# A change to a kernel

A Trainium2 kernel in Tile. Each change is traced through the code before it is run; then its result is given, and at the end why.

## The inputs

From the reference program:

~~~python
D_MODEL = 2048
BATCH = 1
SEQ = 256
DEPTH = 2
N_MIXERS = 2
NORM_EPS = 1e-6
S5_GROUP = 16
S5_GROUPS = D_MODEL // S5_GROUP
S5_STATE = 64
S5_CHUNK = 1024
HEAD_DIM = 64
N_HEADS = D_MODEL // HEAD_DIM
KV_HEADS = N_HEADS // 8
GROUP = N_HEADS // KV_HEADS
Q_DIM = N_HEADS * HEAD_DIM
KV_DIM = KV_HEADS * HEAD_DIM
QKV_DIM = Q_DIM + 2 * KV_DIM
WINDOW = 128
ATTN_BLOCK = 128
D_FF = ((8 * D_MODEL // 3 + 255) // 256) * 256
kernel_name = "hybrid_s5_swa_sink_alibi_swiglu"
_drawn_inputs = setup_inputs
def setup_inputs(seed: int = 0) -> dict:
    key = jax.random.key(seed)
    ks = jax.random.split(key, 20)
    n_a = (DEPTH + 1) // 2
    n_b = DEPTH // 2
    nrm = jax.random.normal
    f32 = jnp.float32
    x = nrm(ks[0], (BATCH, SEQ, D_MODEL), f32)
    norm_mix = 1.0 + 0.02 * nrm(ks[1], (DEPTH, D_MODEL), f32)
    s5_a_re = -0.5 * jnp.exp(0.05 * nrm(ks[2], (n_a, S5_GROUPS, S5_STATE), f32))
    s5_a_im = math.pi * jnp.arange(S5_STATE, dtype=f32)[None, None, :] + 0.02 * nrm(ks[3], (n_a, S5_GROUPS, S5_STATE), f32)
    s5_log_step = jax.random.uniform(ks[4], (n_a, S5_GROUPS), f32, minval=math.log(1e-3), maxval=math.log(1e-1))
    s5_b_re = nrm(ks[5], (n_a, S5_GROUPS, S5_STATE, S5_GROUP), f32) * (2 * S5_GROUP) ** -0.5
    s5_b_im = nrm(ks[6], (n_a, S5_GROUPS, S5_STATE, S5_GROUP), f32) * (2 * S5_GROUP) ** -0.5
    s5_c_re = nrm(ks[7], (n_a, S5_GROUPS, S5_GROUP, S5_STATE), f32) * S5_STATE ** -0.5
    s5_c_im = nrm(ks[8], (n_a, S5_GROUPS, S5_GROUP, S5_STATE), f32) * S5_STATE ** -0.5
    s5_d = nrm(ks[9], (n_a, D_MODEL), f32)
    s5_w_glu = nrm(ks[10], (n_a, D_MODEL, 2 * D_MODEL), f32) * D_MODEL ** -0.5
    attn_w_qkv = nrm(ks[11], (n_b, D_MODEL, QKV_DIM), f32) * D_MODEL ** -0.5
    attn_b_qkv = 0.02 * nrm(ks[12], (n_b, QKV_DIM), f32)
    attn_sinks = 0.5 * nrm(ks[13], (n_b, N_HEADS), f32)
    attn_w_o = nrm(ks[14], (n_b, Q_DIM, D_MODEL), f32) * Q_DIM ** -0.5
    norm_ffn = 1.0 + 0.02 * nrm(ks[15], (DEPTH, D_MODEL), f32)
    ffn_w_gate = nrm(ks[16], (DEPTH, D_MODEL, D_FF), f32) * D_MODEL ** -0.5
    ffn_w_up = nrm(ks[17], (DEPTH, D_MODEL, D_FF), f32) * D_MODEL ** -0.5
    ffn_w_down = nrm(ks[18], (DEPTH, D_FF, D_MODEL), f32) * D_FF ** -0.5
    norm_final = 1.0 + 0.02 * nrm(ks[19], (D_MODEL,), f32)
    return {"x": x, "norm_mix": norm_mix, "s5_a_re": s5_a_re, "s5_a_im": s5_a_im,
            "s5_log_step": s5_log_step, "s5_b_re": s5_b_re, "s5_b_im": s5_b_im,
            "s5_c_re": s5_c_re, "s5_c_im": s5_c_im, "s5_d": s5_d, "s5_w_glu": s5_w_glu,
            "attn_w_qkv": attn_w_qkv, "attn_b_qkv": attn_b_qkv, "attn_sinks": attn_sinks,
            "attn_w_o": attn_w_o, "norm_ffn": norm_ffn, "ffn_w_gate": ffn_w_gate,
            "ffn_w_up": ffn_w_up, "ffn_w_down": ffn_w_down, "norm_final": norm_final}
def setup_inputs(seed=0):
    import zlib
    import numpy as np
    out = dict(_drawn_inputs(seed))
    spreads = {}
    factors = {'norm_mix': 4.409,
     's5_a_re': 8.0,
     'attn_b_qkv': 3.699,
     'norm_ffn': 2.814,
     'norm_final': 2.913}
    for name, (base, spread) in spreads.items():
        noise = np.random.default_rng([zlib.crc32(name.encode()), seed]).standard_normal(out[name].shape)
        drawn = base * np.exp(spread * noise) if base else spread * noise
        out[name] = __import__('jax').numpy.asarray(drawn.astype(out[name].dtype))
    for name, factor in factors.items():
        out[name] = (out[name] * factor).astype(out[name].dtype)
    return out
~~~

## The kernel

This version passes the check below. Parts that the changes do not touch are left out, as marked.

~~~python
from contextlib import ExitStack
from functools import partial
import concourse.bass as bass
import concourse.tile as tile
from concourse import mybir
from concourse._compat import with_exitstack
from concourse.masks import make_identity
F32 = mybir.dt.float32
F32R = mybir.dt.float32r
I32 = mybir.dt.int32
AF = mybir.ActivationFunctionType
ALU = mybir.AluOpType
AX = mybir.AxisListType
PSUM = bass.MemoryType.PSUM
P = 128
D = 2048
T = 256
KT = D // P
NCH = D // 512
EPS = 1e-6
FF = 5632
FFC = FF // 512
PAIR_ORDER = (0, 1, 2, 3, 5, 4, 6, 7)
EARLY_SEVEN = ((0, 4), (0, 2, 6))
SEVEN = (0, 2, 3, 4, 6)
G = 128
NS = 64
GC = 16
EARLY = 4
LEAD = 20
L = 4
NK = T // L
PAIRS = G // 2
HEADS = 32
HD = 64
WIN = 128
NEG = -1.0e30
MAGIC = 12582912.0
SIN_C = (-1.66666666e-01, 8.33333097e-03, -1.98408609e-04, 2.75252571e-06, -2.38889893e-08)
COS_C = (-0.5, 4.16666665e-02, -1.38888842e-03, 2.48010396e-05, -2.75246582e-07, 1.99073248e-09)
EXP_C = (1.0, 0.5, 0.16666415, 0.04166635, 0.00837516, 0.00139411)
def bc(ap, axis, n):
    v = ap.unsqueeze(axis)
    shape = list(v.shape)
    shape[axis] = n
    return v.to_broadcast(shape)
@with_exitstack
def kernel_body(
    ctx: ExitStack,
    tc: tile.TileContext,
    x, norm_mix, a_re, a_im, log_step, b_re, b_im, c_re, c_im, d_skip, w_glu,
    w_qkv, b_qkv, sinks, w_o, norm_ffn, w_gate, w_up, w_down, norm_final, out,
):
    nc = tc.nc
    V, S, PL, PE = nc.vector, nc.scalar, nc.gpsimd, nc.tensor
    uid = [0]
    def nm(s):
        uid[0] += 1
        return f"{s}_{uid[0]}"
    x = x[0]
    out = out[0]
    cp = ctx.enter_context(tc.tile_pool(name="cp", bufs=1))
    pp = ctx.enter_context(tc.tile_pool(name="pp", bufs=4))
    wq = ctx.enter_context(tc.tile_pool(name="wq", bufs=2))
    ps = ctx.enter_context(tc.tile_pool(name="ps", bufs=8, space=PSUM))
    def bank(shape, name="ps"):
        return ps.tile(shape, F32, tag="ps", name=nm(name))
    def turned_tile(name):
        return pp.tile([P, 2, 4, T], F32R, tag="b8", name=nm(name))
    def normed_tile(name):
        return wp.tile([P, 2, 4, T], F32R, tag="xt", name=nm(name), bufs=4)
    class Weights:
        def __init__(self):
            self.src, self.raw, self.hl = [], [], []
            self.third = None
            self.pool = None
            self.used = 0
            self.limit = 0
            self.wide = None
        def add(self, *aps, seven=False, wide=False):
            self.src.append((aps, seven, wide))
        def load(self, upto):
            while len(self.raw) < min(upto, len(self.src)):
                i = len(self.raw)
                aps = self.src[i][0]
                if self.src[i][2] and i % 4 > 1 and self.pool:
                    t = self.pool.tile([P, 4, 512], F32, tag="rx", name=nm("rx"), bufs=2)
                else:
                    t = pp.tile([P, 4, 512], F32, tag="raw", name=nm("raw"), bufs=2)
                v = t.rearrange("p (k s) n -> p s k n", s=len(aps))
                for s, ap in enumerate(aps):
                    nc.sync.dma_start(v[:, s], ap.rearrange("(a p) n -> p a n", p=P))
                self.raw.append(t)
        def place(self, i):
            if i in (1, 4):
                return self.third()
            pool, n = (wp, 1) if i % 3 == 1 else (wq, 2)
            return pool.tile([P, 2, 4, 512], F32R, tag="w", name=nm("w"), bufs=n)
        def high(self, i, keep=lambda ins: ins):
            self.load(i + 1)
            w = self.place(i)
            keep(S.activation(w[:, 0], self.raw[i], AF.Copy))
            self.hl.append((w[:, 0], w[:, 1]))
        def low(self, i, keep=lambda ins: ins, e=V):
            hi, lo = self.hl[i]
            keep(e.tensor_tensor(lo, self.raw[i], hi.bitcast(F32), op=ALU.subtract))
        def sevenths(self, i):
# ... lines 108 to 110 left out
            d = self.pool.tile([P, 2, 3, 512], F32R, tag="sd", name=nm("sd"), bufs=1)
            f = self.pool.tile([P, 4, 512], F32, tag="sf", name=nm("sf"), bufs=1)
# ... lines 113 to 121 left out
        def split(self, upto):
            while len(self.hl) < min(upto, len(self.src)):
                i = len(self.hl)
                if self.src[i][1]:
                    self.sevenths(i)
                else:
                    keep = tc.keep_in_program_order if i and self.src[i - 1][1] else lambda ins: ins
                    self.high(i, keep)
                    self.low(i, keep)
        def next(self):
            i = self.used
            self.used += 1
            self.split(min(i + 3, self.limit))
            n = 7 if self.src[min(i + 6, len(self.src) - 1)][2] else 5
            self.load(i + n)
            return self.hl[i]
    W = Weights()
    G_ORDER = [(0, half, q) for qs in ((0, 2), (1, 3)) for half in range(2) for q in qs]
    G_ORDER += [(c, half, q) for c in range(1, NCH) for half in range(2) for q in range(4)]
    for c, half, q in G_ORDER:
        W.add(w_glu[0, 512 * q : 512 * (q + 1), D * half + 512 * c : D * half + 512 * (c + 1)])
    TWO_ORDER = [(n, q) for n in (0, 1) for q in range(3)] + [(0, 3), (1, 3)]
    def sevens(c):
        return EARLY_SEVEN[c] if c < len(EARLY_SEVEN) else SEVEN
    def add_ffn(i):
        def gu(c):
            for p in PAIR_ORDER:
                W.add(*(w[i, 256 * p : 256 * (p + 1), 512 * c : 512 * (c + 1)] for w in (w_up, w_gate)),
                      seven=p in sevens(c), wide=True)
        def down(c):
            for n in range(NCH):
                W.add(w_down[i, 512 * c : 512 * (c + 1), 512 * n : 512 * (n + 1)], wide=True)
        ffn_order(gu, down)
    def ffn_order(gu, down):
        for c in range(FFC):
            gu(c)
            if c > 0:
                down(c - 1)
        down(FFC - 1)
    add_ffn(0)
    for c, q in [((4, 0)[n], q) for n, q in TWO_ORDER] + [(c, q) for c in (1, 2, 3) for q in range(4)]:
        W.add(w_qkv[0, 512 * q : 512 * (q + 1), 512 * c : 512 * (c + 1)])
    O_ORDER = [(n, q) for qs in ((0, 1), (2,), (3,)) for n in (0, 1) for q in qs]
    O_ORDER += [(n, q) for n in (2, 3) for q in range(4)]
    for n, q in O_ORDER:
        W.add(w_o[0, 512 * q : 512 * (q + 1), 512 * n : 512 * (n + 1)])
    add_ffn(1)
    ident = cp.tile([P, P], F32, name="ident")
    make_identity(nc, ident)
    gcol = cp.tile([P, 3, KT], F32, name="gcol")
    cp.tile([P, 16], F32, name="pad")
    left = []
    slots = []
    def s5(early_piece):
        st = ExitStack()
        with st:
            sp = st.enter_context(tc.tile_pool(name="s5", bufs=1))
            pin = tc.keep_in_program_order
            class Ordered:
                def __init__(self, e):
                    self.e, self.on = e, True
                def __getattr__(self, op):
                    f = getattr(self.e, op)
                    return (lambda *a, **k: pin(f(*a, **k))) if self.on else f
            V, S, PL, PE = (Ordered(e) for e in (nc.vector, nc.scalar, nc.gpsimd, nc.tensor))
            def big(shape, name):
                return sp.tile(shape, F32, tag="b8", name=nm(name), bufs=5)
            def lent(shape, name):
                return pp.tile(shape, F32, tag="b8", name=nm(name))
            def rows(g2):
                return slice(g2 * NS, (g2 + 1) * NS)
            Vt = [sp.tile([P, NK, 2, 32], F32, tag=f"V{hf}", name=f"V{hf}") for hf in range(2)]
            W.third = lambda: sp.tile([P, 2, 4, 512], F32R, tag="V0", name=nm("w3"))
            U = sp.tile([P, 4, 16, NK], F32, name="U")
            early = ExitStack()
            ep = early.enter_context(tc.tile_pool(name="s5early", bufs=1))
            are = sp.tile([G, NS], F32, name="are")
            aim = sp.tile([G, NS], F32, name="aim")
            ls = ep.tile([G, 1], F32, name="ls")
            nrow = ep.tile([2, D // 2], F32, name="nrow")
            Bn = ep.tile([G, 3, NS, GC], F32, name="Bn")
            Cn = pp.tile([G, GC, 2, NS], F32, tag="raw", name="Cn", bufs=2)
            xk = wq.tile([P, L, D // 2], F32, tag="w", name="xk", bufs=2)
            xs = wq.tile([P, 2, 16, 2, L, GC], F32, tag="w", name="xs", bufs=2)
# ... lines 206 to 214 left out
            drow = sp.tile([PAIRS, 32], F32, name="drow")
            nc.sync.dma_start(drow, d_skip[0].rearrange("(a b) -> a b", b=32))
            grow = sp.tile([3 * KT, P], F32, name="grow")
            for i, v in enumerate((norm_ffn[0], norm_mix[1], norm_ffn[1])):
                nc.sync.dma_start(grow[i * KT : (i + 1) * KT], v.rearrange("(a p) -> a p", p=P))
            nc.sync.dma_start(Cn[:, :, 0], c_re[0])
            nc.sync.dma_start(Cn[:, :, 1], c_im[0])
            one = sp.tile([P, NK], F32, name="one")
            V.memset(one, 1.0)
            warm = sp.tile([P, 2], F32, name="warm")
            S.activation(warm[:, 0:1], one[:, 0:1], AF.Sqrt)
            sgn = sp.tile([P, 2], F32, name="sgn")
# ... lines 227 to 229 left out
            both = sp.tile([P, NK, 2], F32, name="both")
            for i in range(2):
                V.tensor_tensor(both[:, :, i], ident[:, 0::2], ident[:, 1::2], op=ALU.add)
            sel = sp.tile([2, NK, 2], F32, name="sel")
# ... lines 234 to 236 left out
            shift = sp.tile([P, 3, 2, L, GC], F32, name="shift")
# ... lines 238 to 244 left out
            drows = sp.tile([PAIRS, 2, L, GC], F32, name="drows")
            PL.memset(drows, 0.0)
            S.copy(Bn[:, 2], Bn[:, 0])
            gb = [bank([P, 512], "gb") for _ in range(2)]
            for hf in range(2):
                PE.matmul(gb[hf], sel.rearrange("p k h -> p (k h)"), nrow[:, 512 * hf : 512 * hf + 512],
                          start=True, stop=True)
            V.on = False
            n_small = [0]
            def small(shape, dt=F32):
                n_small[0] += 1
                return ep.tile(shape, dt, name=f"sm{n_small[0]}")
# ... lines 257 to 274 left out
            den, iv, v = (sp.tile(sh, F32, name=f"den{i}") for i in range(3))
            def one_over_square():
                pin(V.tensor_tensor(den, are, are, op=ALU.mult))
                pin(V.tensor_tensor(v, aim, aim, op=ALU.mult))
                V.tensor_tensor(den, den, v, op=ALU.add)
                V.reciprocal(iv, den)
# ... lines 281 to 300 left out
            LP = sp.tile([G, L, 2, NS], F32, name="LP")
# ... lines 302 to 304 left out
            def cmul(o, a, b, n):
                br = bc(b[:, 0, 0], 1, n)
                bi = bc(b[:, 0, 1], 1, n)
                t = ep.tile([G, 2, NS], F32, tag="cm", name=nm("cm"), bufs=2)[:, :n]
                u = ep.tile([G, 2, NS], F32, tag="cm", name=nm("cm"), bufs=2)[:, :n]
                V.tensor_tensor(o[:, :, 0], a[:, :, 0], br, op=ALU.mult)
                V.tensor_tensor(t, a[:, :, 1], bi, op=ALU.mult)
                V.tensor_tensor(o[:, :, 1], a[:, :, 1], br, op=ALU.mult)
                V.tensor_tensor(u, a[:, :, 0], bi, op=ALU.mult)
                V.tensor_tensor(o[:, :, 0], o[:, :, 0], t, op=ALU.subtract)
                V.tensor_tensor(o[:, :, 1], o[:, :, 1], u, op=ALU.add)
            cmul(LP[:, 1:2], LP[:, 0:1], LP[:, 0:1], 1)
            cmul(LP[:, 2:4], LP[:, 0:2], LP[:, 1:2], 2)
            q_ = sp.tile([G, 2, NS], F32, name="q_")
            nr, t, u, w = (sp.tile(sh, F32, name=f"q{i}") for i in range(4))
            V.on = True
            V.tensor_scalar(nr, LP[:, 0, 0], -1.0, None, ALU.add)
            PL.tensor_tensor(u, LP[:, 0, 1], aim, op=ALU.mult)
# ... lines 323 to 329 left out
            ssq = sp.tile([P, L], F32, name="ssq")
            def squares(j):
                S.activation(U[:, j].rearrange("p a k -> p (a k)"), xk[:, j], AF.Square, accum_out=ssq[:, j : j + 1])
            B1, B2 = big([P, G, GC], "B1"), big([P, G, GC], "B2")
            def turned_b(o, i, evict):
                f = 0 if o is B1 else 1
                b = Bn[:, f : f + 2].rearrange("p r s c -> p (r s) c")
                pt = bank([P, 4, G])
                for c in range(4):
                    PE.transpose(pt[:, c], b[:, :, 4 * i + c], ident)
                evict(o[:, :, 4 * i : 4 * i + 4], pt.rearrange("p c g -> p g c"))
            def negated(o, v):
                S.activation(o, v, AF.Copy, scale=sgn[:, 1:2])
# ... lines 343 to 353 left out
            LR, LI = bank([P, 3, G], "LR"), bank([P, 3, G], "LI")
# ... lines 355 to 363 left out
            LRs = sp.tile([P, 3, G], F32, name="LRs")
            S.copy(LRs, LR)
            X = [lent([P, 16, 2, L, GC], "X") for _ in range(4)]
            def of_groups(ap, t):
                return ap.rearrange("p (h f) c -> p h f c", h=2)[:, :, 16 * t : 16 * t + 16]
            def power(ap, t, j):
                return bc(ap[:, 2 - j].rearrange("p (h f) -> p h f", h=2)[:, :, 16 * t : 16 * t + 16], 3, GC)
            def last_token(t):
                S.copy(X[t][:, :, :, 3].rearrange("p (h a) g c -> p h (a g) c", h=2), of_groups(B1, t))
            tmps = []
            def real_parts(t):
                tmps.append(big([P, 3, 2, 16, GC], "tmp"))
                for j in (2, 1, 0):
                    PL.tensor_tensor(tmps[t][:, j], power(LRs, t, j), of_groups(B1, t), op=ALU.mult)
            pas = {}
            def imag(t, j):
                pas[t, j] = bank([P, 2, 16, GC], "pa")
                V.tensor_tensor(pas[t, j], power(LI, t, j), of_groups(B2, t), op=ALU.mult)
            def token(t, j):
                V.tensor_tensor(X[t][:, :, :, j].rearrange("p a g c -> p (a g) c"),
                                pas[t, j].rearrange("p h f c -> p (h f) c"),
                                tmps[t][:, j].rearrange("p h f c -> p (h f) c"), op=ALU.add)
# ... lines 386 to 388 left out
            LPT = sp.tile([P, L, 2, PAIRS], F32, name="LPT")
# ... lines 390 to 396 left out
            r0, rv2, ry2 = (sp.tile([P, L], F32, name=f"r{i}") for i in range(3))
# ... lines 398 to 406 left out
            def scaled(hf, j, t=None):
                a = slice(0, 32) if t is None else slice(16 * t, 16 * t + 16)
                v, w = (o.rearrange("p (a c) -> p a c", c=GC)[:, a]
                        for o in (xk[:, j, 512 * hf : 512 * hf + 512], gb[hf]))
                V.scalar_tensor_tensor(xs[:, hf, :, :, j].rearrange("p a g c -> p (a g) c")[:, a],
                                       v, r0[:, j : j + 1], w, ALU.mult, ALU.mult)
# ... lines 413 to 419 left out
            def tokens(t, b):
                pu = bank([P, 4, NK, 2], "pu")
                for i in range(4):
                    PE.transpose(
                        pu[:, i].rearrange("p k h -> p (k h)"),
                        xs[:, t // 2, 8 * (t % 2) + 4 * b + i].rearrange("p g j c -> p (g j c)"), ident,
                    )
                S.copy(
                    U[:, t].rearrange("p (h a) k -> p h a k", h=2)[:, :, 4 * b : 4 * b + 4],
                    pu.rearrange("p a k h -> p h a k"),
                )
# ... lines 431 to 434 left out
            lp = st.enter_context(tc.tile_pool(name="s5late", bufs=1))
            xt = {}
            def turned_x(t, b):
                px = bank([P, 4, P], "px")
                for i in range(4):
                    PE.transpose(px[:, i], X[t][:, 4 * b + i].rearrange("p g j c -> p (g j c)"), ident)
                xt[t, b] = lp.tile([P, 4, 2, NS], F32, tag="xt", name=nm("xt"), bufs=4)
                S.copy(xt[t, b].rearrange("p a r s -> p a (r s)"), px)
            pvs = {}
            def added(t, b):
                pv = pvs[t, b] = bank([P, 2, 4, NK], "pv")
                for i in range(4):
                    for ri in range(2):
                        for g2 in range(2):
                            r = rows(g2)
                            PE.matmul(pv[r, ri, i], xt[t, b][r, i, ri], U[r, t, 4 * b + i], start=True, stop=True)
            def kept(t, b, copy):
                p0 = 16 * (b // 2) + 8 * (t % 2) + 4 * (b % 2)
                copy(Vt[t // 2][:, 1:, :, p0 : p0 + 4], pvs[t, b].rearrange("p r a k -> p k r a")[:, : NK - 1])
            scan = []
            def scan_tables(hf):
                scan.append(bank([P, 2, 2, 2, 32], "scan"))
                re, im = (LPT[:, 3, ri].rearrange("p (h f a) -> p f h a", h=2, f=2)[:, hf] for ri in range(2))
                for o, v, f in ((0, re, 1.0), (1, re, 1.0), (2, im, 1.0), (3, im, -1.0)):
                    S.mul(scan[hf][:, 0, o // 2, o % 2].rearrange("p (h a) -> p h a", h=2), v, f)
# ... lines 460 to 475 left out
            def lead(n):
                for i in range(n):
                    step(0)
# ... lines 479 to 481 left out
            def imag_and_tokens(t):
                for j in (2, 1):
                    imag(t, j)
                for j in (2, 1):
                    token(t, j)
                imag(t, 0)
                token(t, 0)
# ... lines 489 to 519 left out
            idm = sp.tile([P, GC], F32, name="idm")
# ... lines 521 to 564 left out
            dcol = lp.tile([P, PAIRS], F32, name="dcol")
            S.copy(dcol, pc)
            dd = lp.tile([P, PAIRS, GC], F32, name="dd")
# ... lines 568 to 593 left out
            def first_states(q):
# ... lines 595 to 598 left out
                for ri, l0, l1, op in ((0, lr, li, ALU.add), (1, li, lr, ALU.subtract)):
                    tmp = lp.tile([P, 16, L, GC], F32, tag="tmpT", name=nm("tmpT"))
# ... lines 601 to 622 left out
            def kernels(pks, keep=lambda ins: ins):
                ks = []
                for pk in pks:
                    k = lp.tile([P, 16, GC], F32, tag="k", name=nm("k"), bufs=4)
# ... lines 627 to 637 left out
            M = {}
            def at(pair):
                return pair % 32 // 16, pair % 16 // 8, pair // 32 * 8 + pair % 8
            py = {}
            def own_tokens(q):
                py[q] = [bank([P, 2, 4, L * GC], "py") for _ in range(2)]
                for mm in range(2):
                    for i in range(4):
                        for h in range(2):
                            hf, t2, a = at(16 * q + 8 * mm + 4 * h + i)
                            for g2 in range(2):
                                r = rows(g2)
                                PE.matmul(py[q][g2][h * NK : (h + 1) * NK, mm, i], U[r, 2 * hf + t2, a],
                                          M[hf][r, t2, a].rearrange("p j c -> p (j c)"),
                                          start=mm == 0 and i == 0, stop=False)
            St = {}
            def copied(q, k0, k1):
                a = q // 2 * 16
                return S.copy(St[q][:, :, :, k0:k1], Vt[q % 2][:, k0:k1, :, a : a + 16].rearrange("p k r a -> p r a k"))
            gt = {}
            def outputs(q, mms=(0, 1), keep=lambda ins: ins):
                for mm in mms:
                    for i in range(4):
                        for ri in range(2):
                            for h in range(2):
                                place = 8 * mm + 4 * h + i
                                for g2 in range(2):
                                    r = rows(g2)
                                    keep(PE.matmul(py[q][g2][h * NK : (h + 1) * NK, mm, i], St[q][r, ri, place],
                                                   Tt[q][r, place, ri].rearrange("p j c -> p (j c)"),
                                                   start=False, stop=mm == 1 and i == 3 and ri == 1))
                                    keep = lambda ins: ins
            def activated(q, mm):
                y = lp.tile([P, L, 4, 2, GC], F32, tag="xt", name=nm("y"), bufs=4)
                for g2 in range(2):
                    S.activation(y[:, :, :, g2].rearrange("p j a c -> p a j c"),
                                 py[q][g2][:, mm].rearrange("p a (j c) -> p a j c", j=L), AF.Gelu_apprx_tanh)
                return y
            def turned(m, y, keep):
                pt = bank([P, L, 2, NK], "pt")
                for j in range(L):
                    PE.transpose(pt[:, j].rearrange("p h k -> p (h k)"), y[:, j].rearrange("p a g c -> p (a g c)"),
                                 ident)
                if m // 2 not in gt:
                    gt[m // 2] = turned_tile("gt")
                a0 = 2 * (m % 2)
                hi, lo = (gt[m // 2][:, i, a0 : a0 + 2].rearrange("p h (k j) -> p h k j", j=L) for i in range(2))
                v = pt.rearrange("p j h k -> p h k j")
                keep(S.copy(hi, v))
                keep(V.tensor_tensor(lo, v, hi.bitcast(F32), op=ALU.subtract))
            def split_outputs(q, ys):
                for mm in range(2):
                    turned(2 * q + mm, ys[mm], pin)
            def end(a, b, between=lambda: None):
                outputs(a)
                ya = [activated(a, mm) for mm in range(2)]
                between()
                outputs(b, (0,))
                split_outputs(a, ya)
                outputs(b, (1,), pin)
                yb = [activated(b, mm) for mm in range(2)]
                return lambda: split_outputs(b, yb)
# ... lines 700 to 705 left out
            st0 = wq.tile([P, 2, 2, 16, NK], F32, tag="w", name="St0", bufs=2)
            St[0], St[2] = st0[:, 0], st0[:, 1]
            cuts = [0, 28, 52, 60, NK]
            def copies(qs, k1):
                for q in qs:
                    pin(copied(q, cuts[cuts.index(k1) - 1], k1))
# ... lines 712 to 722 left out
            def more(n):
                for i in range(min(n, NK - 1 - reached[1])):
                    step(1, keep=pin)
            rest = cuts[1:]
            def copies_so_far():
                while rest and rest[0] <= reached[1] + 1:
                    copies((1, 3), rest.pop(0))
# ... lines 730 to 754 left out
    def rms_scale(pool, ssq, shape, keep=lambda ins: ins, between=lambda: None):
        v = pool.tile(shape, F32, tag="rv", name=nm("rv"), bufs=2)
        s = pool.tile(shape, F32, tag="rs", name=nm("rs"), bufs=2)
        y = pool.tile(shape, F32, tag="ry", name=nm("ry"), bufs=2)
        t = pool.tile(shape, F32, tag="rt", name=nm("rt"), bufs=2)
# ... lines 760 to 763 left out
        keep(V.tensor_tensor(t, y, y, op=ALU.mult))
        keep(V.scalar_tensor_tensor(t, t, -0.5, v, ALU.mult, ALU.mult))
        keep(V.scalar_tensor_tensor(y, t, 1.5, y, ALU.add, ALU.mult))
        return y
    def products(acc, xq, w, a, t, first, last, keep=lambda ins: ins, seeded=False):
        x_ = xq[:, :, a, t * P : (t + 1) * P]
        keep(PE.matmul(acc, x_[:, 0], w[0][:, a], start=first, stop=False, skip_group_check=seeded))
        PE.matmul(acc, x_[:, 0], w[1][:, a], start=False, stop=False, skip_group_check=seeded)
        PE.matmul(acc, x_[:, 1], w[0][:, a], start=False, stop=last, skip_group_check=seeded)
    def piece(acc, xq, first, last, late=None, seeded=False):
        w = W.next()
        for a in range(4):
            keep = lambda ins: ins
            if a == 2 and late:
                late()
                keep = tc.keep_in_program_order
            for t in range(2):
                products(acc[t], xq, w, a, t, first and a == 0, last and a == 3, keep, seeded)
    def linear(xt, n_pieces=None, halves=False):
        n_pieces = n_pieces or len(xt)
        acc = [bank([P, 512], "acc") for _ in range(2)]
        if halves:
            ws = [W.next() for _ in range(n_pieces)]
            for t in range(2):
                for q in range(n_pieces):
                    for a in range(4):
                        products(acc[t], xt[q], ws[q], a, t, q == 0 and a == 0, q == n_pieces - 1 and a == 3)
            return acc
        for q in range(n_pieces):
            piece(acc, xt[q], q == 0, q == n_pieces - 1)
            n = -(-len(left) // max(1, n_pieces - 1 - q))
            for _ in range(n):
                left.pop(0)()
            if slots:
                for f in slots.pop(0):
                    f()
        return acc
    def two_linear(xt):
        accs = [[bank([P, 512], "acc") for _ in range(2)] for _ in range(2)]
        for i, (n, q) in enumerate(TWO_ORDER):
            piece(accs[n], xt[q], q == 0, q == 3)
            for _ in range(-(-len(left) // max(1, 6 - i))):
                left.pop(0)()
        return accs
    def block_tile():
        return wp.tile([P, 4, T], F32, tag="bt", name=nm("bt"), bufs=1)
    dp = ctx.enter_context(tc.tile_pool(name="dp", bufs=2, space=bass.MemoryType.DRAM))
    def through_dram(o, v):
        d = dp.tile([4, P, 384], F32, name=nm("pd"), tag="pd")[:, :, : v.shape[2]]
        for t in range(4):
            nc.gpsimd.dma_start(d[t].rearrange("(q k) e -> k q e", q=4), v[32 * t : 32 * t + 32])
        nc.gpsimd.dma_start(o, d.rearrange("t p e -> p t e"))
    def act_tile():
        return wp.tile([P, 2, 512], F32, tag="act", name=nm("act"), bufs=2)
    def moved(src, land):
        v = block_tile()
        V.transpose(v.rearrange("p a t -> p (a t)").rearrange("p (q t a k) -> p t a q k", q=4, t=2, a=4),
                    src.rearrange("p t (a q k) -> p t a q k", a=4, q=4))
        through_dram(land.rearrange("p t c -> p (t c)").rearrange("p (b e) -> p b e", b=4),
                     v.rearrange("p a t -> p (a t)").rearrange("p (q e) -> p q e", q=4))
        return land.rearrange("p t c -> p (t c)").rearrange("p (b t a k) -> p b t a k", b=4, t=2, a=4)
    class Norm:
        def __init__(self, g, blocks=(), through=()):
            self.g, self.blocks, self.through = g, blocks, through
            ssq = wp.tile([P, 32], F32, tag="ssq", name=nm("ssq"), bufs=2)
            self.ssq = ssq[:, : 2 * NCH].rearrange("p (t n) -> p t n", t=2)
            self.xt, self.late = [None] * NCH, []
        def square(self, n, t, junk):
            S.activation(junk[:, t], h[:, n, t], AF.Square, accum_out=self.ssq[:, t, n : n + 1])
        def chunk(self, n, t):
            if t == 0:
                return
            land = act_tile()
            for t in range(2):
                self.square(n, t, land)
            if n in self.blocks:
                o = normed_tile("xT").rearrange("p i a t -> p (i a t)")
                left.extend([lambda: None] * 2 + [partial(self.forms, n, o, moved(h[:, n], land))])
            else:
                left.extend(self.late)
                o = self.xt[n] = normed_tile("xT")
                lv = moved(h[:, n], land)
                def split():
                    gc = gcol[:, self.g, 4 * n : 4 * n + 4]
                    for a in range(4):
                        S.activation(o[:, 0, a].rearrange("p (t b k) -> p b t k", t=2, b=4), lv[:, :, :, a], AF.Copy,
                                     scale=gc[:, a : a + 1])
                        for t in range(2):
                            hi, lo = (o[:, i, a, t * P : t * P + P].rearrange("p (b k) -> p b k", b=4)
                                      for i in range(2))
                            V.scalar_tensor_tensor(lo, lv[:, :, t, a], gc[:, a : a + 1], hi.bitcast(F32),
                                                   ALU.mult, ALU.subtract)
                self.late = [split]
                if n == NCH - 1:
                    left.extend([lambda: None] * 3 + self.late)
        def forms(self, n, o, v):
            gc = gcol[:, self.g, 4 * n : 4 * n + 4]
            self.xt[n] = []
            for j in range(2):
                part = o[:, 1024 * j : 1024 * j + 1024]
                make = self.sums if 2 * n + j in SEVEN else self.plain
                self.xt[n].append(make(n, j, part, v[:, :, :, 2 * j : 2 * j + 2], gc[:, 2 * j : 2 * j + 2]))
        def sums(self, n, j, o, v, gc):
            g0, g1 = gc[:, 0:1], gc[:, 1:2]
            hi = o.rearrange("p (f t) -> p f t", f=8)
            tag, bufs = ("xo", 1) if j else ("xs", 4)
            lo = W.pool.tile([P, 8, P], F32R, tag=tag, name=nm(tag), bufs=bufs)
            f = W.pool.tile([P, 4, 512], F32, tag="u", name=nm("xf"), bufs=1)
# ... lines 872 to 882 left out
            names = ((0, 0), (1, 0), (1, 1), "s1", "s2", "s3", "s4", (0, 1))
            return {x: (hi[:, i], lo[:, i]) for i, x in enumerate(names)}
        def plain(self, n, j, o, v, gc):
            e, xt = o.rearrange("p (i a t) -> p i a t", i=2, a=2), {}
            for a in range(2):
                g = gc[:, a : a + 1]
                S.activation(e[:, 0, a].rearrange("p (t b k) -> p b t k", t=2, b=4), v[:, :, :, a], AF.Copy, scale=g)
                for t in range(2):
                    eh, el = (e[:, i, a, t * P : (t + 1) * P] for i in range(2))
                    eb = [x.rearrange("p (b k) -> p b k", b=4) for x in (eh, el)]
                    V.scalar_tensor_tensor(eb[1], v[:, :, t, a], g, eb[0].bitcast(F32), ALU.mult, ALU.subtract)
                    xt[a, t] = eh, el
            return xt
        def scale(self):
            s = wp.tile([P, 2], F32, tag="ss", name=nm("ss"), bufs=2)
            V.tensor_reduce(s, self.ssq, AX.X, ALU.add)
            return rms_scale(wp, s, [P, 2])
    class Last(Norm):
        def chunk(self, n, t):
            if n == 0 and t == 0:
                self.w = pp.tile([P, D], F32, tag="b8", name="nf")
                nc.scalar.dma_start(self.w, norm_final.unsqueeze(0).to_broadcast([P, D]))
                warm = wp.tile([P, 1], F32, name="warm")
                tc.keep_in_program_order(S.activation(warm, ident[:, 0:1], AF.Sqrt))
            if t == 0:
                self.junk = act_tile()
            self.square(n, t, self.junk)
            hc = h[:, n, t]
            wc = self.w[:, 512 * n : 512 * n + 512]
            if n < NCH - 1:
                V.tensor_tensor(hc, hc, wc, op=ALU.mult)
                return
            s = wp.tile([P, 1], F32, tag="ss", name=nm("ss"), bufs=2)
            V.tensor_reduce(s, self.ssq[:, t], AX.X, ALU.add)
            r = rms_scale(wp, s, [P, 1])
            rows = slice(t * P, (t + 1) * P)
            a, b = h[:, :2, t], h[:, 2:, t]
            o = out[rows].rearrange("p (n c) -> p n c", n=NCH)
            V.tensor_scalar(a, a, r, None, ALU.mult)
            nc.sync.dma_start(o[:, :2], a)
            S.activation(b[:, 0], b[:, 0], AF.Copy, scale=r)
            V.scalar_tensor_tensor(hc, hc, r, wc, ALU.mult, ALU.mult)
            nc.scalar.dma_start(o[:, 2:], b)
    def glu(norm):
        def load_h(c):
            for t in range(2):
                cs = slice(512 * c, 512 * c + 512)
                tc.keep_in_program_order(nc.sync.dma_start(h[:, c, t], x[t * P : (t + 1) * P, cs]))
        for c in range(NCH):
            left.append(partial(load_h, c))
            if c == 0:
                pa, pb = accs
                for _, half, q in G_ORDER[EARLY:8]:
                    piece(accs[half], gt[q], q == 0, q == 3)
                    if left:
                        left.pop(0)()
            else:
                pa = linear(gt)
                pb = linear(gt)
            act = act_tile()
            for t in range(2):
                hc = h[:, c, t]
                sg = act[:, t]
                S.activation(sg, pb[t], AF.Sigmoid)
                V.tensor_tensor(sg, pa[t], sg, op=ALU.mult)
                V.tensor_tensor(hc, hc, sg, op=ALU.add)
                norm.chunk(c, t)
    def pop_left(pieces):
        for _ in range(-(-len(left) // max(1, pieces))):
            left.pop(0)()
    def swiglu(norm, out_norm):
        ht = {}
        r = [None]
        free = []
        def three(acc, x_, w, first, last):
            PE.matmul(acc, x_[0], w[0], start=first, stop=False)
            PE.matmul(acc, x_[0], w[1], start=False, stop=False)
            PE.matmul(acc, x_[1], w[0], start=False, stop=last)
        M = {"m1": ((0, 0), "b11"), "c11": ((1, 0), "b21"), "c12": ("s4", "b22"), "c21": ((1, 1), "t4"),
             "m5": ("s1", "t1"), "m6": ("s2", "t2"), "m7": ("s3", "t3")}
        SUMS_FIRST = ("m6", "m7", "m5", "c21", "m1", "c11", "c12")
        ORDER = ("m1", "c11", "c12", "m6", "m7", "m5", "c21")
        BANKS = ("m1", "c11", "c12", "m6", "m7", "m5", "c21", "c22")
        FREED = ("m1", "m6", "m7", "m5", "c11", "c12", "c21", "c22")
        def gu(c):
            acc = {m: bank([P, 512], "acc") for m in BANKS}
            begun = set()
            us = []
            sv = sevens(c)
            last = [p for p in PAIR_ORDER if p in sv][-1]
            def to(m):
                first = m not in begun
                begun.add(m)
                return acc[m], first
            def sums():
                u = W.pool.tile([P, 4, 512], F32, tag="u", name=nm("u"), bufs=1)
                us.append(u)
                S.copy(u[:, 0], acc["m1"])
                V.tensor_tensor(u[:, 1], u[:, 0], acc["m6"], op=ALU.add)
                V.tensor_tensor(u[:, 2], u[:, 1], acc["m7"], op=ALU.add)
                V.tensor_tensor(u[:, 3], u[:, 2], acc["m5"], op=ALU.add)
                V.tensor_tensor(u[:, 1], u[:, 1], acc["m5"], op=ALU.add)
            for i, p in enumerate(PAIR_ORDER):
                w = W.next()
                xt = norm.xt[p // 2][p % 2]
                if p in sv:
                    for m in ORDER if i == 0 or PAIR_ORDER[i - 1] not in sv else SUMS_FIRST:
                        a, first = to(m)
                        x_, b = M[m]
                        three(a, xt[x_], w[b], first, m[0] == "m" and p == last)
                else:
                    for k in range(2):
                        for s, t in ((1, 0), (1, 1), (0, 0), (0, 1)):
                            a, first = to(f"c{t + 1}{2 - s}")
                            three(a, xt[k, t], [w[j][:, 2 * k + s] for j in range(2)], first, p == 7 and k == 1)
                if p == last if c > 0 else i == 5:
                    sums()
                pop_left((4 if c == 0 else 7) - i)
            (u,) = us
            if c == 0:
                r[0] = norm.scale()
            sg = act_tile()
            for t, m in enumerate(("c11", "c21")):
                V.tensor_tensor(u[:, 2 * t], u[:, 2 * t], acc[m], op=ALU.add)
                S.activation(sg[:, t], u[:, 2 * t], AF.Silu, scale=r[0][:, t : t + 1])
            for t, m in enumerate(("c12", "c22")):
                g = 1 + 2 * t
                V.tensor_tensor(u[:, g], u[:, g], acc[m], op=ALU.add)
                V.scalar_tensor_tensor(sg[:, t], u[:, g], r[0][:, t : t + 1], sg[:, t], ALU.mult, ALU.mult)
            o = turned_tile("hT")
            ht[c] = o
            free.append([acc[m] for m in FREED])
            def send():
                lv = moved(sg, act_tile())
                def split():
                    for t in range(2):
                        hi, lo = (o[:, i, :, t * P : t * P + P].rearrange("p a (b k) -> p a b k", b=4)
                                  for i in range(2))
                        v = lv[:, :, t].rearrange("p b a k -> p a b k")
                        S.activation(hi, v, AF.Copy)
                        V.tensor_tensor(lo, v, hi.bitcast(F32), op=ALU.subtract)
                left.extend([lambda: None] * 2 + [split])
            left.append(send)
        def seeded(n):
            acc = free[-1][2 * n : 2 * n + 2]
            for t in range(2):
                S.copy(acc[t], h[:, n, t])
            return acc
        def down(c):
            end = c == FFC - 1
            for n in range(NCH):
                acc = seeded(n)
                if end and out_norm.g is None and n == NCH - 1:
                    w = W.next()
                    for t in range(2):
                        for a in range(4):
                            products(acc[t], ht[c], w, a, t, False, a == 3, seeded=True)
                else:
                    piece(acc, ht[c], False, True, seeded=True)
                pop_left(NCH - n)
                for t in range(2):
                    S.copy(h[:, n, t], acc[t])
                    if end:
                        out_norm.chunk(n, t)
        ffn_order(gu, down)
    def attention(norm, out_norm, after):
        with tc.tile_pool(name="at", bufs=1) as ap:
            ji = ap.tile([P, 384], I32, name="ji")
            PL.iota(ji[:, 0:128], pattern=[[1, 128]], base=0, channel_multiplier=-1)
            PL.iota(ji[:, 128:384], pattern=[[1, 256]], base=-WIN, channel_multiplier=-1)
            nd = ap.tile([P, 384], F32, name="nd")
            PL.tensor_copy(nd, ji)
            PL.affine_select(nd[:, 0:128], nd[:, 0:128], pattern=[[-1, 128]], compare_op=ALU.is_ge, fill=NEG,
                             base=0, channel_multiplier=1)
            PL.affine_select(nd[:, 128:384], nd[:, 128:384], pattern=[[-1, 256]], compare_op=ALU.is_ge, fill=NEG,
                             base=WIN, channel_multiplier=1)
            PL.affine_select(nd[:, 128:384], nd[:, 128:384], pattern=[[1, 256]], compare_op=ALU.is_gt, fill=NEG,
                             base=0, channel_multiplier=-1)
            sk = ap.tile([P, HEADS], F32, name="sk")
            nc.gpsimd.dma_start(sk, sinks[0].unsqueeze(0).to_broadcast([P, HEADS]))
            def bias(c):
                b = ap.tile([P, 512], F32, tag="bias", name=nm("bias"))
                nc.sync.dma_start(b, b_qkv[0, 512 * c : 512 * c + 512].unsqueeze(0).to_broadcast([P, 512]))
                return b
# ... lines 1067 to 1069 left out
            r8 = ap.tile([P, 2], F32, name="r8")
            V.tensor_scalar(r8, r, HD ** -0.5, None, ALU.mult)
            kv = ap.tile([P, 2, 512], F32, name="kv")
            for t in range(2):
                V.scalar_tensor_tensor(kv[:, t], acc[t], r[:, t : t + 1], b, ALU.mult, ALU.add)
            kT = ap.tile([P, 4, 2, P], F32, name="kT")
            def turn_k():
                for t in range(2):
                    pt = bank([HD, 4, P], "tr")
                    for c in range(4):
                        PE.transpose(pt[:, c], kv[:, t, HD * c : HD * c + HD], ident)
                    S.copy(kT[:HD, :, t], pt)
                    V.tensor_copy(kT[HD:, :, t], pt)
            turn_k()
            ot = []
            def heads(c, q):
                st = {}
                def turn_q():
                    st["qT"] = ap.tile([P, 4, 2, P], F32, tag="qT", name=nm("qT"), bufs=2)
                    for t in range(2):
                        pt = bank([P, 4, P], "tr")
                        for a in range(4):
                            PE.transpose(pt[:, a], q[:, t, a * P : (a + 1) * P], ident)
                        (S.copy if t else V.tensor_copy)(st["qT"][:, :, t], pt)
                    ot.append(turned_tile("oT"))
                def scores(g4):
                    s = ap.tile([P, 4, 384], F32, tag="sc", name=nm("sc"), bufs=2)
                    cols = ((0, slice(0, 128)), (1, slice(128, 384)))
                    mx = ap.tile([P, 4, 2], F32, tag="mx", name=nm("mx"), bufs=2)
                    for i in range(4):
                        hd = 4 * g4 + i
                        rows = slice((hd % 2) * HD, (hd % 2) * HD + HD)
                        pq = st["qT"][rows, hd // 2]
                        sp_ = bank([P, 384], "at")
                        PE.matmul(sp_[:, 0:128], pq[:, 0], kT[rows, c, 0], start=True, stop=True)
                        PE.matmul(sp_[:, 128:384], pq[:, 1], kT[rows, c].rearrange("p a b -> p (a b)"),
                                  start=True, stop=True)
                        slope = 2.0 ** (-8.0 * (8 * c + hd + 1) / HEADS)
                        V.scalar_tensor_tensor(s[:, i], nd, slope, sp_, ALU.mult, ALU.add)
# ... lines 1109 to 1113 left out
                    es = ap.tile([P, 4, 2], F32, tag="es", name=nm("es"), bufs=2)
                    V.tensor_tensor(es, mx, skb, op=ALU.add)
                    S.activation(es, es, AF.Exp)
                    sm = ap.tile([P, 4, 2], F32, tag="sm", name=nm("sm"), bufs=2)
# ... lines 1118 to 1128 left out
                def moved_s(g4):
                    v = ap.tile([P, 12, P], F32, tag="bs", name=nm("bs"))
                    V.transpose(v.rearrange("p b k -> p (b k)").rearrange("p (q b k) -> p b q k", q=4, k=32),
                                st[g4].rearrange("p i (b q k) -> p (i b) q k", b=3, q=4))
                    pT = ap.tile([P, 4, 384], F32, tag="pT", name=nm("pT"), bufs=2)
                    through_dram(pT, v.rearrange("p b k -> p (b k)").rearrange("p (q e) -> p q e", q=4))
                    pv = pT.rearrange("p t (i b k) -> p i b t k", i=4, b=3)
                    st["pT", g4] = [[pv[:, i, b3] for b3 in range(3)] for i in range(4)]
                def turned_s(g4):
                    pT = ap.tile([P, 4, 384], F32, tag="pT", name=nm("pT"), bufs=2)
                    pv = pT.rearrange("p i (b k) -> p i b k", b=3)
                    for i in range(4):
                        pt = bank([P, 3, P], "tr")
                        for b3 in range(3):
                            PE.transpose(pt[:, b3], st[g4][:, i, b3 * P : (b3 + 1) * P], ident)
                        (S.copy if i % 2 else V.tensor_copy)(pv[:, i], pt)
                    st["pT", g4] = [[pv[:, i, b3] for b3 in range(3)] for i in range(4)]
                def values(g4):
                    v0, v1 = (kv[:, t, 256 + HD * c : 256 + HD * c + HD] for t in range(2))
                    for i2 in range(2):
                        po = bank([P, 2, P], "po")
                        hs = [(po[e * HD : (e + 1) * HD], st["pT", g4][2 * i2 + e]) for e in range(2)]
                        for o, pT in hs:
                            PE.matmul(o[:, 0], v0, pT[0], start=True, stop=True)
                        for o, pT in hs:
                            PE.matmul(o[:, 1], v0, pT[1], start=True, stop=False)
                        for o, pT in hs:
                            PE.matmul(o[:, 1], v1, pT[2], start=False, stop=True)
                        a = 2 * g4 + i2
                        v = po.rearrange("p t q -> p (t q)")
# ... lines 1159 to 1162 left out
            for c in range(4):
                b = bias(c)
                acc = linear(norm.xt) if c else acc0
                tc.keep_in_program_order(S.mul(b, b, HD ** -0.5))
                q = act_tile()
                for t in range(2):
                    V.scalar_tensor_tensor(q[:, t], acc[t], r8[:, t : t + 1], b, ALU.mult, ALU.add)
                turn_q, scores, turned_s, values = heads(c, q)
                turned = [partial(turned_s, g4) for g4 in range(2)] if c == 3 else []
                late = late or [lambda: None] * 2
                slots.append([turn_q, partial(scores, 0)])
# ... lines 1174 to 1177 left out
            slots.extend([turned[1:], late[1:]])
            accs = [[bank([P, 512], "acc") for _ in range(2)] for _ in range(2)]
            for n, q in O_ORDER[:8]:
                piece(accs[n], ot[q], q == 0, q == 3)
                if slots:
                    for f in slots.pop(0):
                        f()
        after()
        for n in range(NCH):
            acc = accs[n] if n < 2 else linear(ot, 4)
            for t in range(2):
                hc = h[:, n, t]
                V.tensor_tensor(hc, hc, acc[t], op=ALU.add)
                out_norm.chunk(n, t)
    accs = []
    def early_piece(gt, half, q, late=None):
        if len(accs) <= half:
            accs.append([bank([P, 512], "acc") for _ in range(2)])
        piece(accs[half], gt[q], q == 0, False, late)
    gt = s5(early_piece)
    W.limit = len(W.src)
    wp = ctx.enter_context(tc.tile_pool(name="wp", bufs=1))
    h = wp.tile([P, NCH, 2, 512], F32, name="h")
    ffn = ExitStack()
    def ffn_pool():
        W.pool = ffn.enter_context(tc.tile_pool(name="ffn", bufs=1))
        W.pool.tile([P, 40], F32, name=nm("pad"))
# ... lines 1205 to 1214 left out
_INS = ["x", "norm_mix", "s5_a_re", "s5_a_im", "s5_log_step", "s5_b_re", "s5_b_im", "s5_c_re", "s5_c_im",
        "s5_d", "s5_w_glu", "attn_w_qkv", "attn_b_qkv", "attn_sinks", "attn_w_o", "norm_ffn",
        "ffn_w_gate", "ffn_w_up", "ffn_w_down", "norm_final"]
_OUTS = [((1, 256, 2048), "float32")]
def kernel(**inputs):
# ... lines 1220 to 1226 left out
    for name in _INS:
        a = _np.ascontiguousarray(inputs[name])
        arrays[f"in_{name}_dram"] = a
        args.append(nc.dram_tensor(f"in_{name}_dram", a.shape, _mybir.dt.from_np(a.dtype), kind="ExternalInput").ap())
    for i, (shape, dtype) in enumerate(_OUTS):
        dt = _mybir.dt.from_np(_np.dtype(dtype))
        args.append(nc.dram_tensor(f"out_{i}_dram", shape, dt, kind="ExternalOutput").ap())
# ... lines 1234 to 1238 left out
~~~

## The check

Each version is built for the chip and then run in the instruction-level simulator with its race detector on. The run must end, and the outputs must be finite and agree with the reference within bounds. A version can fail by a data race, a semaphore race, a deadlock, NaN or inf, wrong values, a read of memory that it has not written, or a refusal by the build. The simulator fills memory that was never written with NaN and refuses most reads of bytes that still belong to an earlier tile. Tile gives a tile its slot at its first write; tiles of one tag take their slots in the order in which the code first writes them, while other ready work may be reordered; a deadlock over slots is found when the kernel is built.

## Change 1, to the kernel above

~~~diff
--- before.py
+++ after.py
@@ -140,6 +140,7 @@
     G_ORDER += [(c, half, q) for c in range(1, NCH) for half in range(2) for q in range(4)]
     for c, half, q in G_ORDER:
         W.add(w_glu[0, 512 * q : 512 * (q + 1), D * half + 512 * c : D * half + 512 * (c + 1)])
+    LAST_ORDER = [(n, c) for c in (FFC - 2, FFC - 1) for n in (0, 1, 2)] + [(3, FFC - 2), (3, FFC - 1)]
     TWO_ORDER = [(n, q) for n in (0, 1) for q in range(3)] + [(0, 3), (1, 3)]
     def sevens(c):
         return EARLY_SEVEN[c] if c < len(EARLY_SEVEN) else SEVEN
@@ -148,16 +149,21 @@
             for p in PAIR_ORDER:
                 W.add(*(w[i, 256 * p : 256 * (p + 1), 512 * c : 512 * (c + 1)] for w in (w_up, w_gate)),
                       seven=p in sevens(c), wide=True)
+        def part(n, c):
+            W.add(w_down[i, 512 * c : 512 * (c + 1), 512 * n : 512 * (n + 1)], wide=True)
         def down(c):
             for n in range(NCH):
-                W.add(w_down[i, 512 * c : 512 * (c + 1), 512 * n : 512 * (n + 1)], wide=True)
-        ffn_order(gu, down)
-    def ffn_order(gu, down):
+                part(n, c)
+        def last():
+            for n, c in LAST_ORDER:
+                part(n, c)
+        ffn_order(gu, down, last)
+    def ffn_order(gu, down, last):
         for c in range(FFC):
             gu(c)
-            if c > 0:
+            if 0 < c < FFC - 1:
                 down(c - 1)
-        down(FFC - 1)
+        last()
     add_ffn(0)
     for c, q in [((4, 0)[n], q) for n, q in TWO_ORDER] + [(c, q) for c in (1, 2, 3) for q in range(4)]:
         W.add(w_qkv[0, 512 * q : 512 * (q + 1), 512 * c : 512 * (c + 1)])
@@ -1029,22 +1035,26 @@
                 S.copy(acc[t], h[:, n, t])
             return acc
         def down(c):
-            end = c == FFC - 1
             for n in range(NCH):
                 acc = seeded(n)
-                if end and out_norm.g is None and n == NCH - 1:
-                    w = W.next()
-                    for t in range(2):
-                        for a in range(4):
-                            products(acc[t], ht[c], w, a, t, False, a == 3, seeded=True)
-                else:
-                    piece(acc, ht[c], False, True, seeded=True)
+                piece(acc, ht[c], False, True, seeded=True)
                 pop_left(NCH - n)
                 for t in range(2):
                     S.copy(h[:, n, t], acc[t])
-                    if end:
-                        out_norm.chunk(n, t)
-        ffn_order(gu, down)
+        def add(n, acc):
+            for t in range(2):
+                hc = h[:, n, t]
+                V.tensor_tensor(hc, hc, acc[t], op=ALU.add)
+                out_norm.chunk(n, t)
+        def last():
+            accs = [[bank([P, 512], "acc") for _ in range(2)] for _ in range(3)]
+            for i, (n, c) in enumerate(LAST_ORDER[:6]):
+                piece(accs[n], ht[c], c == FFC - 2, c == FFC - 1)
+                pop_left(4 - i)
+                if c == FFC - 1:
+                    add(n, accs[n])
+            add(3, linear([ht[c] for c in (FFC - 2, FFC - 1)], halves=out_norm.g is None))
+        ffn_order(gu, down, last)
     def attention(norm, out_norm, after):
         with tc.tile_pool(name="at", bufs=1) as ap:
             ji = ap.tile([P, 384], I32, name="ji")
~~~

### Trace

**Step 1. The hunks in order.**
- Hunk 1 adds `LAST_ORDER`. With `FFC = 11` it is (0,9), (1,9), (2,9), (0,10), (1,10), (2,10), (3,9), (3,10). It touches no memory.
- Hunk 2 splits the `W.add` of `w_down` into `part(n, c)`. It adds `last()` and makes `ffn_order` call `down(c - 1)` only for 0 < c < 10, then `last()`. It touches the weight stream: tags `raw`, `rx`, `w`.
- Hunk 3 reduces `down` to the ordinary path. It adds `add(n, acc)`, which reads PSUM and reads and writes `h`, and a compute-side `last()`. That takes six banks of tag `ps` for `accs` and two more inside `linear`, and reads `ht[9]` and `ht[10]` (tag `b8`, pool `pp`, four slots). It drains the `left` list with `pop_left(4 - i)`.

**Step 2. Does the weight stream match its use?** Both sides go through the same `ffn_order`.
- At c = 0 there is only `gu(0)`. At c = 1 come `gu(1)`, `down(0)`. At c = 5 come `gu(5)`, `down(4)`. At c = 9 come `gu(9)`, `down(8)`. At c = 10 there is `gu(10)` alone, then `last()`.
- The adding side lists eight parts in `LAST_ORDER`. The computing side calls `piece` for `LAST_ORDER[:6]`, each with one `W.next()`. Then `linear` takes two for (3,9) and (3,10).
- That is 8 and 8, in the same order. The old code had `down(9)` and `down(10)`, also 8, so the indices `i` in `place` and the slot classes `i % 3` keep their values.

The stream agrees.

**Step 3. Does `halves=True` hold two weight tiles too long?** `linear` then calls `W.next()` twice before any matmul. The second call splits up to `min(i + 3, self.limit)`. A third tile beyond these two would need the slot of the first.
- `halves` is set when `out_norm.g is None`. `Last` is the norm whose old special branch tested the same thing, at the end of the weight list.
- There, with k = len(src) − 2, the calls split to min(k + 3, len) and min(k + 4, len). Both stop at len, so nothing is split beyond tiles k and k + 1.

This closes by `W.limit = len(W.src)`.

**Step 4. PSUM groups and banks.**
- `accs[n][t]` gets `start=True` only at c = 9, a = 0, on its first product: `first and a == 0`, with `first` being `c == FFC - 2`. The stop comes at c = 10, a = 3.
- Each accumulator is `[P, 512]` F32, 2048 bytes, one whole bank. The Trainium skill says a first matmul clears the bits of its bank only, so the six open groups do not disturb each other.
- Six plus two for `linear` makes eight banks, matching `bufs=8`. The earlier holders are the eight `acc` of `gu(10)`, whose readers (`sums`, the four additions, the Silu operands) are all written before `last()`. `free[-1]` of `gu(10)` is no longer seeded.

In `add`, `V.tensor_tensor(hc, hc, acc[t], op=ALU.add)` has one PSUM input and one SBUF input, which is legal on VectorE. Since the accumulation no longer includes `h`, adding it is right; `h` already holds the results of `down(0)` to `down(8)`. The arithmetic is sound.

**Step 5. When is `ht[10]` written, and when is it first read?** In `gu(c)`, `o = turned_tile("hT")` and `ht[c] = o` only name the tile. Its bytes come from `split`: `S.activation(hi, v, AF.Copy)` and `V.tensor_tensor(lo, v, ...)`. `split` is queued by `send`, through `left.extend([lambda: None] * 2 + [split])`, and `send` itself is queued by `left.append(send)` at the end of `gu`.

So four pops are needed after `gu(10)` before `split` runs: `send`, two empty functions, `split`.

State of `left` on entry: `down(8)` runs after `gu(9)`.
- n = 0: ceil(1/4) = 1 pops `send`, leaving 3.
- n = 1: ceil(3/3) = 1, leaving 2.
- n = 2: ceil(2/2) = 1, leaving 1.
- n = 3: ceil(1/1) = 1 pops `split`, leaving 0.

`gu(10)` then starts and stays empty, and ends with `left = [send]`.

Now `last()` by hand, where each `piece` comes before its `pop_left(4 - i)`:
- i = 0, (0,9): `piece` reads `ht[9]`; `pop_left(4)` pops ceil(1/4) = 1, `send`; left is [none, none, split].
- i = 1, (1,9): `piece`; `pop_left(3)` pops ceil(3/3) = 1; left is [none, split].
- i = 2, (2,9): `piece`; `pop_left(2)` pops ceil(2/2) = 1; left is [split].
- i = 3, (0,10): `piece(accs[0], ht[10], False, True)` is issued now, with `split` still in the list. Only afterwards does `pop_left(1)` run it.

**Step 6. Can anything run `split` inside that fourth piece?** `piece` calls `W.next()`, which splits and loads weights, and calls `late()` only if it was passed; `last` passes none. `products` only issues matmuls. Neither touches `left`.

`ht[9]` is safe: its `split` was popped in `down(8)` at n = 3. The old code needed exactly four pieces of `down(9)` before the first read of `ht[10]`, and `down` had four. The new order has only three pieces of c = 9 in front, because (3,9) moved to the end.

So all 24 matmuls of piece (0,10) read `x_[:, 0]` and `x_[:, 1]` of `ht[10]` before any write of that tile is written in the program.

**Step 7. Could reordering put the write first?** Dependencies come from the order in which accesses are traced. A read traced before the write makes the write wait for the read, never the reverse. No schedule lets these matmuls see the values.

The tile also has no slot before its first write, so the read is of a tile without contents. What lies there is never-written memory, or bytes of an earlier `b8` tile such as `hT` of chunk 6.

How the builder itself handles a read of a tile without a slot is not printed. It could refuse the build, or the slot request could end in a deadlock.

**Step 8. The remaining places.** At i = 4 and 5, `pop_left(0)` and `pop_left(-1)` use max(1, ...) = 1 and empty the list; `pop_left(1)` at i = 3 has already run `split`, so (1,10) and (2,10) read a written `ht[10]`. `add(0, ...)` queues norm work that those calls or `linear` drain; `halves` pops nothing, but `Last.chunk` queues nothing either. Both FFN layers run `last()`, so the first layer already meets the fault.

**Step 9. Weighing.** Weights, banks, accumulation and operands agree. The delayed `split` is one piece short: `ht[10]` is read by piece (0,10) before it is written, certain on every schedule. The forecast is a refused read of memory that the tile has never written; a refusal or a slot deadlock at build is the less likely form.

Verdict before the run: it reads memory that it has not written, or goes out of bounds (chance of passing: 3 in 100).

### Result

The version read memory that it had not written, or went out of bounds.

~~~text
RuntimeError: Attempt to read data for sbuf tensor hT_797_7744 (id: 637) accessed memory that's potentially conflicting with
  - hT_605_5990 (line 69, id: 481)
~~~

## Trying a fix

Steps 5 and 6 found this fault. `hT_797_7744` is then likely `ht[10]` of the first layer, and `hT_605_5990` an earlier `b8` tile whose bytes it read. The repair must pop all four entries within the three pieces before (0,10), without changing `LAST_ORDER` or its weight stream.

~~~diff
--- before.py
+++ after.py
@@ -1051,5 +1051,5 @@
             for i, (n, c) in enumerate(LAST_ORDER[:6]):
                 piece(accs[n], ht[c], c == FFC - 2, c == FFC - 1)
-                pop_left(4 - i)
+                pop_left(3 - i)
                 if c == FFC - 1:
                     add(n, accs[n])
~~~

The first three calls now pop one, two and one entries: `send`, two empty functions, `split`. `ht[10]` is written before piece (0,10) reads it. Later calls still empty the list, so each `act` tile is read before the second next one is written. The remaining risk is a hidden fault in the new tail, in its norm handoff or in the eight banks; the recounted slots and weight tiles show none. Chance of passing: 90 in 100.

The patched version passed the check.

The run confirms that the patched version passes the check, in the simulator and not on a chip. The patch cures the fault: the tile's writer is now issued before its first reader, with no wait beyond the one that this reader needs for its data, and nothing of the change undone. It gives up one piece of distance between `send` and `split`, since the second call pops two entries. Only the pops move, and `ht[10]` is the one `hT` tile whose write thereby comes ahead of its first read, so the run bears out that `hT_797_7744` is `ht[10]`.

## Why change 1 failed

The deciding rule comes from the order of the code and the stated check: Tile's own dependencies follow the order in which accesses are traced, so by them a reader issued before its writer never waits for it, and most reads of bytes that still belong to an earlier tile are refused. Before the change, the four pieces and four pops of `down(9)` protected these lines.

On a chip the matmuls would likewise take bytes not yet written for chunk 10, hence wrong sums (not run).

The trace in hindsight. The forecast was right. Step 5 decided it, and step 6 excluded any hidden pop inside `piece`. Recounted: 24 matmuls per piece, eight weight parts on both sides, eight banks. Two details are false, without effect on the verdict. In step 3 a third weight tile has a slot of its own, since tag `w` has two slots in `wq` and one in `wp`; only a fourth would need the slot of the first. In step 4 the Silu reads `u`, not a bank. Step 7 left open whether the build would refuse or deadlock: the result settles that the version was built and the read was refused, over an earlier `hT` as that step named among its possibilities. The patched version passed with `LAST_ORDER`, the banks and the weight stream as the change left them, in line with steps 2 and 4. Steps 3 and 8 take the calls of `swiglu`, with their norms and their number, from lines left out; the deciding steps 5 and 6 rest on printed lines.

To carry over. When a change reorders or shortens work that drains a list of deferred closures, count the pops between the queuing of a tile's writer and the first instruction that reads the tile, and place that read on the right side of the pop.
